# A change to a kernel

A Trainium2 kernel in raw Bass. Each change is traced through the code before it is run; then its result is given, and at the end why.

## The inputs

From the reference program:

~~~python
D_MODEL = 1024
BATCH = 1
SEQ = 256
DEPTH = 2
GRID_W = 64
CTX_LEN = 256
N_MOD = 6
NORM_EPS = 1e-6
NEG_INF = -1e30
ROPE_BASE = 10000.0
Q_BLOCK = 128
A_HEAD_DIM = 64
A_HEADS = D_MODEL // (2 * A_HEAD_DIM)
A_WIDTH = A_HEADS * A_HEAD_DIM
WIN_ROWS_MAX = 8
WIN_COLS = 16
B_WIDTH = D_MODEL // 2
B_CONV = 31
C_WIDTH = D_MODEL // 2
C_CONV = 3
D_QK_DIM = 64
D_V_DIM = 2 * D_QK_DIM
D_HEADS = D_MODEL // (4 * D_QK_DIM)
D_QK_COLS = D_HEADS * 2 * D_QK_DIM
D_WIDTH = D_HEADS * D_V_DIM
EVEN_IN = 3 * A_WIDTH + 2 * B_WIDTH
EVEN_OUT = A_WIDTH + B_WIDTH
ODD_IN = 3 * C_WIDTH + 2 * D_QK_COLS + D_WIDTH
ODD_OUT = C_WIDTH + D_WIDTH
N_GROUPS = 4
EXPERTS_PER_GROUP = 8
N_EXPERTS = N_GROUPS * EXPERTS_PER_GROUP
TOP_K = 2
D_EXPERT = D_MODEL // 4
N_EVEN = (DEPTH + 1) // 2
N_ODD = DEPTH // 2
kernel_name = "hybrid_natten_conformer_shortconv_diffattn_hmoe_dit"
_drawn_inputs = setup_inputs
def setup_inputs(seed: int = 0) -> dict:
    key = jax.random.key(seed)
    ks = iter(jax.random.split(key, 32))
    def nrm(shape, scale):
        return jax.random.normal(next(ks), shape, jnp.float32) * scale
    return {
        "x": nrm((BATCH, SEQ, D_MODEL), 1.0),
        "c": nrm((BATCH, D_MODEL), 1.0),
        "ctx": nrm((BATCH, CTX_LEN, D_MODEL), 1.0),
        "c_ctx": nrm((D_MODEL,), 1.0),
        "w_mod": nrm((DEPTH, D_MODEL, N_MOD * D_MODEL), D_MODEL ** -0.5),
        "b_mod": nrm((DEPTH, N_MOD * D_MODEL), 0.02),
        "norm_mix": 1.0 + nrm((DEPTH, D_MODEL), 0.05),
        "norm_ffn": 1.0 + nrm((DEPTH, D_MODEL), 0.05),
        "norm_final": 1.0 + nrm((D_MODEL,), 0.05),
        "even_w_in": nrm((N_EVEN, D_MODEL, EVEN_IN), D_MODEL ** -0.5),
        "even_w_out": nrm((N_EVEN, EVEN_OUT, D_MODEL), EVEN_OUT ** -0.5),
        "even_rpb": nrm((N_EVEN, A_HEADS, 2 * WIN_ROWS_MAX - 1, 2 * WIN_COLS - 1), 0.02),
        "even_dw": nrm((N_EVEN, B_CONV, B_WIDTH), B_CONV ** -0.5),
        "even_dw_b": nrm((N_EVEN, B_WIDTH), 0.01),
        "even_ln_g": 1.0 + nrm((N_EVEN, B_WIDTH), 0.05),
        "even_ln_b": nrm((N_EVEN, B_WIDTH), 0.01),
        "odd_w_in": nrm((N_ODD, D_MODEL, ODD_IN), D_MODEL ** -0.5),
        "odd_w_out": nrm((N_ODD, ODD_OUT, D_MODEL), ODD_OUT ** -0.5),
        "odd_conv": nrm((N_ODD, C_CONV, C_WIDTH), C_CONV ** -0.5),
        "odd_lambda": nrm((N_ODD, 4, D_QK_DIM), 0.1),
        "odd_subln": 1.0 + nrm((N_ODD, D_V_DIM), 0.05),
        "moe_wg": nrm((DEPTH, D_MODEL, N_GROUPS), D_MODEL ** -0.5),
        "moe_bg": nrm((DEPTH, N_GROUPS), 0.01),
        "moe_we": nrm((DEPTH, D_MODEL, N_EXPERTS), D_MODEL ** -0.5),
        "moe_be": nrm((DEPTH, N_EXPERTS), 0.01),
        "moe_w1": nrm((DEPTH, N_EXPERTS, D_MODEL, D_EXPERT), D_MODEL ** -0.5),
        "moe_w3": nrm((DEPTH, N_EXPERTS, D_MODEL, D_EXPERT), D_MODEL ** -0.5),
        "moe_w2": nrm((DEPTH, N_EXPERTS, D_EXPERT, D_MODEL), D_EXPERT ** -0.5),
    }
def setup_inputs(seed=0):
    import zlib
    import numpy as np
    out = dict(_drawn_inputs(seed))
    spreads = {}
    factors = {'even_rpb': 3.094, 'odd_subln': 2.754}
    for name, (base, spread) in spreads.items():
        noise = np.random.default_rng([zlib.crc32(name.encode()), seed]).standard_normal(out[name].shape)
        drawn = base * np.exp(spread * noise) if base else spread * noise
        out[name] = jnp.asarray(drawn.astype(out[name].dtype))
    for name, factor in factors.items():
        out[name] = (out[name] * factor).astype(out[name].dtype)
    return out
~~~

## The kernel

This version passes the check below. Parts that the changes do not touch are left out, as marked.

~~~python
from contextlib import ExitStack
import numpy as np
import concourse.bass as bass
from concourse import mybir
F32 = mybir.dt.float32
I32 = mybir.dt.int32
F16 = mybir.dt.float16
ALU = mybir.AluOpType
ACT = mybir.ActivationFunctionType
AX = mybir.AxisListType
P = 128
D = 1024
SEQ = 256
CTX = 256
TOK = SEQ + CTX
NCH = D // P
GRID_W = 64
WIN_COLS = 16
EPS = 1e-6
NEG = -1e30
A_HEADS = 8
A_DIM = 64
TAPS = 31
PAD = TAPS // 2
# ... lines 25 to 40 left out
LATENT, CONTEXT = 0, 1
# ... lines 42 to 70 left out
MOD_AFTER = {2 * m + 1: lv for m, lv in enumerate([(0, 5), (1, 0), (1, 1), (1, 3), (1, 4), (1, 5)])}
COL_AFTER = {2: (0, 3), 4: (0, 4)}
EVEN_BLOCKS = [("u", 0, 6), ("g", 0, 8), ("u", 1, 7), ("g", 1, 9), ("q", 0, 0), ("q", 1, 1),
               ("k", 0, 2), ("k", 1, 3), ("v", 0, 4), ("v", 1, 5)]
NORM_ORDER = [(1, 0, 3, 2), (3, 2, 1, 0), (1, 0, 3, 2), (1, 0), (1, 0)]
# ... lines 76 to 78 left out
def psum_plan():
    jobs = []
    def add(name, who, wide=1):
        jobs.append((name, who, wide))
    def transposed(k, *tiles):
        for t in tiles:
            for a in (0, 1):
                add(("hT", k, t, a), "act" if a else "dve")
# ... lines 87 to 93 left out
    def norm_and_logits(l, early):
# ... lines 95 to 99 left out
        add(("out", l, 0, 1), "dve")
        add(("lgT", l, 1), "act")
        for t in early + (1,):
            add(("lg", l, t), "dve")
        by_rows(l, *(early + (1,))[:1])
        transposed(k, 0)
# ... lines 106 to 117 stand in the diff
        for f in (0, 1):
            add((what, b, f), "act")
        if i in MOD_BEHIND:
            add(("mod",) + MOD_BEHIND[i], "dve")
    for n in range(UNITS):
        add(("PT", n), "act", 2)
# ... lines 124 to 129 left out
        if n in MOD_AFTER:
            add(("mod",) + MOD_AFTER[n], "dve")
        if n in COL_AFTER:
            add(("col",) + COL_AFTER[n], "dve")
    add(("OC", 3), "act")
    add(("mean",), "dve")
    add(("mod", 1, 2), "dve")
    add(("col", 1, 1), "dve")
    add(("col", 1, 0), "dve")
# ... lines 139 to 144 left out
    add(("slots", 0, 0), "dve")
    add(("slots", 0, 1), "dve")
    add(("col", 1, 4), "dve")
    add(("col", 1, 3), "dve")
    def stream(s):
# ... lines 150 to 152 left out
        for what, b, ft in CONV_WITH[k]:
            add((what, b, ft), "act" if what == "cc" else "dve")
    stream(LATENT)
    for what, s in (("dq", CONTEXT), ("dk", None)):
# ... lines 157 to 185 left out
    add(("slots", 1, 0), "dve")
    add(("slots", 1, 1), "dve")
    plan, drained, last_of_bank, at = {}, {"act": 0, "dve": 0}, {}, 0
    for n, (name, who, wide) in enumerate(jobs):
        at += at % wide
        banks = [(at + k) % BANKS for k in range(wide)]
        drained[who] += 1
        plan[name] = dict(n=n, bank=banks[0], wide=wide, full=n + 1, who=who, drained=drained[who],
                          before=[last_of_bank[b] for b in banks if b in last_of_bank])
        for b in banks:
            last_of_bank[b] = name
        at += wide
# ... lines 198 to 204 stand in the diff
    return at
EVEN_SLOTS = []
for i in range(len(EVEN_BLOCKS)):
    EVEN_SLOTS.append((("in0", i), 1))
    if i in MOD_BEHIND:
        EVEN_SLOTS.append((("mod",) + MOD_BEHIND[i], 4))
# ... lines 211 to 224 left out
def trunk(nc, A):
    plan = psum_plan()
    at = slots_before()
    ctx = ExitStack()
    with ctx:
# ... lines 230 to 234 left out
        ring = sb("ring", [P, RING, SLOT])
        RH = sb("RH", [P, 4096])
        RT = sb("RT", [P, 4096])
# ... lines 238 to 247 left out
        RM = sb("RM", [P, 2288])
        BIAS = sb("BIAS", [P, 4, 6, 64])
        PR = sb("PR", [P, 2, 512])
        chan = sb("chan", [P, 4, 40])
        cols = sb("cols", [P, 4, 2, 2, 4, 2])
        small = sb("small", [P, 256])
# ... lines 254 to 268 left out
        hT = RT[:, :].rearrange("p (c t) -> p c t", c=NCH)
# ... lines 270 to 272 left out
        PROBS = [PR[:, :, :], G[:, 0, :].rearrange("p (h k) -> p h k", h=2), G[:, 1, :].rearrange("p (h k) -> p h k", h=2)]
# ... lines 274 to 276 left out
        chan_rows = PR[:, 0, :]
        LAMROW = PR[:, 0, 0:256]
        V = RAB[:, 0:2048].rearrange("p (t d) -> p t d", t=4)
        Y = RAB[:, 2048:4096].rearrange("p (c t) -> p c t", c=4)
        DP = RAB[:, 2048:4096].rearrange("p (n k) -> p n k", n=4)
        Z = RM[:, :].rearrange("p (c s t) -> p c s t", c=4, s=2)
# ... lines 283 to 285 left out
        CU = RM[:, 0:4 * (SEQ + 2)].rearrange("p (c t) -> p c t", c=4)
        CC = RM[:, 1032:1032 + 1024].rearrange("p (c t) -> p c t", c=4)
        BIASF = BIAS[:, :, :, :].rearrange("p h j k -> p (h j k)")
        COS, SIN = BIASF[:, 0:SEQ], BIASF[:, SEQ:2 * SEQ]
# ... lines 290 to 306 left out
        sumsq = small[:, 0:20].rearrange("p (k t) -> p k t", k=5)
        root = small[:, 20:40].rearrange("p (k t) -> p k t", k=5)
        rstd = small[:, 40:60].rearrange("p (k t) -> p k t", k=5)
        eps = small[:, 60:61]
        nmax = small[:, 64:96]
        m1 = small[:, 96:97]
        m2 = small[:, 97:98]
        sums = small[:, 100:108]
        rsum = small[:, 112:116]
        lam = small[:, 116:124]
        subln = small[:, 124:125]
        sublns = small[:, 125:126]
        dss = small[:, 128:136]
# ... lines 320 to 325 stand in the diff
            names = "abcd"[:len(shape)]
            return RM[:, at:at + n].rearrange(f"p ({' '.join(names)}) -> p {' '.join(names)}",
                                              **{k: v for k, v in zip(names, shape)})
        logits = temp(0, 4, GROUPS + EXPERTS)
        chosen = RM[:, 144:208].bitcast(F16).rearrange("p (t e) -> p t e", t=4)
# ... lines 331 to 344 left out
        act_drained = sem("act_drained")
        dve_drained = sem("dve_drained")
        landed = [sem(f"landed{i}") for i in range(RING)]
        ring_free = sem("ring_free")
# ... lines 349 to 351 left out
        ld_const, ld_x, ld_ctx, ld_c, ld_bmod, ld_rows, ld_grow, ld_router, ld_lam, ld_rot, ld_final = (
            sem(n) for n in ("ld_const", "ld_x", "ld_ctx", "ld_c", "ld_bmod", "ld_rows", "ld_grow", "ld_router",
# ... lines 354 to 362 left out
        hT_latent, hT_context = sem("hT_latent"), sem("hT_context")
# ... lines 364 to 366 left out
        z_clear = sem("z_clear")
# ... lines 368 to 416 left out
        def hT_drained(eng, k):
            last = NORM_ORDER[k][-1]
            drained(eng, "hT", k, last, 0)
            drained(eng, "hT", k, last, 1)
# ... lines 421 to 424 left out
        def full(eng, *name):
            eng.wait_ge(psum_full, plan[name]["full"])
            return bank_of(name)
        def drained(eng, *name):
            job = plan[name]
            eng.wait_ge(act_drained if job["who"] == "act" else dve_drained, job["drained"])
# ... lines 431 to 443 left out
        def chained(eng, semaphore):
            count = [0]
            def step(ins, wait=True):
                count[0] += 1
                ins.then_inc(semaphore, 1)
# ... lines 449 to 454 left out
        def _(sp):
            sp.dma_start(const[:, :], A["consts"]).then_inc(ld_const, 16)
            slots_filled = [0]
            def load(halves):
# ... lines 459 to 461 left out
                for dst, src in halves(ring[:, n % RING, :]):
                    sp.dma_start(dst, src).then_inc(landed[n % RING], 16)
# ... lines 464 to 473 left out
            def modulation(l, vectors):
                for v in vectors:
                    w = A["w_mod"][l][:, D * v:D * (v + 1)]
                    for i in range(4):
                        def two_chunks(slot):
                            rows = w[512 * (i // 2):512 * (i // 2 + 1), :].rearrange("(p j) n -> p j n", j=4)
                            for r in (0, 1):
                                yield slot[:, D * r:D * (r + 1)], rows[:, 2 * (i % 2) + r, :]
                        load(two_chunks)
            def experts(l):
                base = at[f"moe{l}"]
                assert slots_filled[0] == base
                def weight(slot, landing, i, q, k):
# ... lines 487 to 489 left out
                    for a in (0, 1):
                        if k < 2:
                            src = w[:, 512 * a:512 * (a + 1), :].rearrange("e (p j) n -> p (e j n)", j=4)
                        else:
                            src = w.rearrange("e (p f) n -> p f (e n)", p=P)[:, a, :]
                        sp.dma_start(slot[:, 1024 * a:1024 * (a + 1)], src).then_inc(landing, 16)
# ... lines 496 to 528 left out
                    for q in range(PER_LOOP):
                        in_ring(i, q, 0)
                        in_ring(i, q, 1)
                        in_ring(i, q - 1, 2)
                in_ring(LAST_GROUP, PER_LOOP - 1, 2)
                slots_filled[0] += MOE_SLOTS
# ... lines 535 to 543 stand in the diff
                modulation(l, (v,))
            modulation(1, (2,))
            for b in range(4):
                columns(A["even_w_out"][0], b, rows="tiles")
            experts(0)
            for i, (_, _, b) in enumerate(ODD_BLOCKS):
                if i == 2:
                    sp.wait_ge(y_back[0], 16)
                columns(A["odd_w_in"][0], b, rows="tiles")
            for b in range(4):
                columns(A["odd_w_out"][0], b, rows="tiles")
# ... lines 555 to 557 left out
        def _(pe):
            order = iter(plan)
            used = [0]
            def open_bank(*name):
                assert next(order) == name, name
                for before in plan[name]["before"]:
                    drained(pe, *before)
                return bank_of(name)
            def close(mm):
                mm.then_inc(psum_full, 1)
            free_due = [0]
            def free(k):
                free_due[0] += k
            def freed(mm):
                if free_due[0]:
                    mm.then_inc(ring_free, free_due[0])
                    free_due[0] = 0
            def slot(n):
                pe.wait_ge(landed[n % RING], 32 * (n // RING + 1))
                return ring[:, n % RING, :].rearrange("p (c n) -> p c n", n=BLK)
            def modulation(l, v, first):
                bank = open_bank("mod", l, v)
                pe.wait_ge(c_silu, 1)
                for c in range(NCH):
                    if c % 2 == 0:
                        w = slot(first + c // 2).rearrange("p c n -> p (c n)").rearrange("p (r n) -> p r n", r=2)
                    for j in range(4):
                        mm = pe.matmul(bank[32 * j:32 * j + 32, 0:BLK], csilu[:, c, :], w[:, c % 2, BLK * j:BLK * (j + 1)],
                                       start=(c == 0), stop=(c == NCH - 1))
                        if c == 0 and j == 0:
                            freed(mm)
                close(mm)
                free(4)
            def columns_of(l, v):
                bank = open_bank("col", l, v)
                if v in (1, 4):
                    pe.wait_ge(row_scale, 2 * l + (1 if v == 1 else 2))
                else:
                    drained(pe, "mod", l, v)
                pick = ident.rearrange("p (j k) -> p j k", j=4)[:, :, 0:2]
                for hf in (0, 1):
                    mm = pe.matmul(bank[:, 8 * hf:8 * hf + 8].rearrange("p (j s) -> p j s", j=4),
                                   modrow[:, v, P * hf:P * (hf + 1)], pick, start=True, stop=True)
                    freed(mm)
                close(mm)
            def transpose_tile(k, t):
                pe.wait_ge(x_normed, h_before[k] + NORM_ORDER[k].index(t) + 1)
                for a in (0, 1):
                    bank = open_bank("hT", k, t, a)
                    for j in range(4):
# ... lines 608 to 620 stand in the diff
                        freed(mm)
                return mm
            def by_token(bank, w, tiles, chunk_of):
                for i, t in enumerate(tiles):
                    for c in range(NCH):
                        mm = pe.matmul(bank[:, BLK * i:BLK * (i + 1)], chunk_of(c, t), w[:, c, :],
                                       start=(c == 0), stop=(c == NCH - 1))
                        if c == 0:
                            freed(mm)
                return mm
            def feature_logits(l, t):
                k = 1 + 2 * l
                for a in (0, 1):
                    drained(pe, "hT", k, t, a)
                pe.wait_ge(ld_router, 16 * 6 * (l + 1))
                bank = open_bank("lgT", l, t)
                for c in range(NCH):
                    p = 64 * (c % 2)
                    mm = pe.matmul(bank[p:p + 64, 0:P], WR[:, c, :], hT[:, c, P * t:P * (t + 1)],
                                   start=(c < 2), stop=(c >= NCH - 2))
                    freed(mm)
                close(mm)
            def token_logits(l, t):
                bank = open_bank("lg", l, t)
# ... lines 645 to 648 left out
                close(mm)
            def tile_rows(l, t):
                for a in (0, 1):
                    bank = open_bank("h2", l, t, a)
                    for j in range(4):
                        mm = pe.transpose(bank[:, P * j:P * (j + 1)], hT[:, 4 * a + j, P * t:P * (t + 1)], ident)
                        freed(mm)
                    close(mm)
# ... lines 657 to 710 left out
            def experts(l):
# ... lines 712 to 793 left out
                def used(i, q, ks):
                    first = isinstance(i, int) and i == 0
                    free(sum(not (first and (q, k) in HELD) for k in ks))
# ... lines 797 to 824 left out
                for q in range(PER_LOOP):
                    step(LAST_GROUP, q, c[q], ahead=(q < PER_LOOP - 1))
                Hd(LAST_GROUP, PER_LOOP - 1)
                Dn(LAST_GROUP, PER_LOOP - 1)
                used(LAST_GROUP, PER_LOOP - 1, (2,))
# ... lines 830 to 845 stand in the diff
                drained(pe, "q", ft // 2, ft % 2)
                drained(pe, "k", ft // 2, ft % 2)
                k0 = 0 if qt < 2 else SEQ
                for hh in (0, 1):
                    p = slice(A_DIM * hh, A_DIM * (hh + 1))
                    mm = pe.matmul(bank[:, hh, k0:TOK], QK[p, ft, P * qt:P * (qt + 1)], QK[p, 4 + ft, k0:TOK],
# ... lines 852 to 857 stand in the diff
                w = slot(at["in0", i])
                if what == "v":
                    for tp in (0, 1):
                        bank = open_bank(what, b, tp)
                        close(by_token(bank, w, (2 * tp, 2 * tp + 1), lambda c, t: hT[:, c, P * t:P * (t + 1)]))
# ... lines 863 to 869 stand in the diff
            def probs_T(n):
                bank = open_bank("PT", n)
                pe.wait_ge(probs_ready, n + 1)
                for hh in (0, 1):
                    for kt in range(0 if n % 4 < 2 else 2, 4):
                        mm = pe.transpose(bank[:, hh, P * kt:P * (kt + 1)], PROBS[n % 3][:, hh, P * kt:P * (kt + 1)], ident)
                        freed(mm)
                close(mm)
            def weighted(what, hp):
                bank = open_bank(what, hp)
# ... lines 880 to 886 left out
                for i, kt in enumerate(tiles):
                    for hh in (0, 1):
                        p, h = slice(A_DIM * hh, A_DIM * (hh + 1)), 2 * hp + hh
                        mm = pe.matmul(bank[p, 0:SEQ], V[:, kt, A_DIM * h:A_DIM * (h + 1)], probs[:, hh, i, :],
                                       start=(i == 0), stop=(kt == 3))
                close(mm)
            mods = iter(range(len(MOD_AFTER)))
            for n in range(UNITS):
# ... lines 895 to 901 left out
                if n in MOD_AFTER:
                    modulation(*MOD_AFTER[n], at["mod"] + 4 * next(mods))
# ... lines 904 to 907 left out
            pe.wait_ge(conv_step, 4 * TAPS)
# ... lines 909 to 944 left out
            def stream_T(s):
                banks = [open_bank("xT", s, i) for i in range(4)]
                for t in (2 * s + 1, 2 * s):
                    pe.wait_ge(x_normed, h_before[2] + NORM_ORDER[2].index(t) + 1)
# ... lines 949 to 980 left out
            def projected(what, b):
                w = slot(in1[what, b])
                tok = SEQ if what == "dq" else TOK
                for ft in (0, 1):
                    bank = open_bank(what, b, ft)
                    first = b == 0 and ft == 0
                    close(by_feature(bank[:, 0:tok], w, ft, hT[:, :, 0:tok],
                                     stream=(LATENT if what == "dq" else CONTEXT) if first else None))
# ... lines 989 to 1034 left out
            w = [slot(at["out1"] + b) for b in range(4)]
# ... lines 1036 to 1039 left out
            for g in (0, 1):
                bank = open_bank("DT", g)
# ... lines 1042 to 1044 left out
                close(mm)
            drained(pe, "DT", 1)
            def mixed_half(t, h):
                open_bank("out", 1, t, h)
                close(out_of(banks[t, h], dT, range(4, NCH), w, t, h))
                if t == 0:
                    free(2)
# ... lines 1052 to 1059 left out
        def _(act):
            step = chained(act, act_step)
            def drain(out, bank, func=ACT.Copy, **kw):
                act.activation(out, bank, func, **kw).then_inc(act_drained, 1)
            for s, name in ((LATENT, "c"), (CONTEXT, "c_ctx")):
                src = A[name][0] if name == "c" else A[name]
# ... lines 1066 to 1076 stand in the diff
                    act.dma_start(modrow[s:P:32, v, :], bias[v]).then_inc(ld_bias1[v], 16)
                    if v in (1, 4):
                        name = "norm_mix" if v == 1 else "norm_ffn"
                        act.dma_start(grow[s:P:32, v // 4, :],
                                      A[name][1].rearrange("(j n) -> j n", n=BLK)).then_inc(ld_bias1[v], 16)
            def store_gate(l, v):
                drained(act, "mod", l, v)
                for s in (LATENT, CONTEXT)[:2 - l]:
                    act.dma_start(gate_row[l, v][s, :].rearrange("(j n) -> j n", n=BLK),
                                  modrow[s:P:32, v, :]).then_inc(gate_stored[l, v], 16)
            def router_weights(l):
                for a in (0, 1):
                    half = slice(512 * a, 512 * (a + 1))
                    act.dma_start(WR[:, 4 * a:4 * a + 4, 0:GROUPS],
                                  A["moe_wg"][l, half, :].rearrange("(c p) n -> p c n", p=P)).then_inc(ld_router, 16)
                    act.dma_start(WR[:, 4 * a:4 * a + 4, GROUPS:GROUPS + EXPERTS],
                                  A["moe_we"][l, half, :].rearrange("(c p) n -> p c n", p=P)).then_inc(ld_router, 16)
                act.dma_start(RB[:, 0:GROUPS], A["moe_bg"][l:l + 1, :].broadcast_to([P, GROUPS])).then_inc(ld_router, 16)
                act.dma_start(RB[:, GROUPS:], A["moe_be"][l:l + 1, :].broadcast_to([P, EXPERTS])).then_inc(ld_router, 16)
            def position_bias(h):
                rpb = A["even_rpb"]
                rows, cols = rpb.shape[2:]
                for half, row in ((0, 5), (1, 4)):
                    src = bass.AP(rpb.tensor, (h * rows + row) * cols + WIN_COLS - GRID_W,
                                  [[1, GRID_W], [cols, 6], [1, GRID_W]])
                    act.dma_start(BIAS[64 * half:64 * half + 64, h % 4, :, :], src).then_inc(ld_bias[h % 4], 16)
            act.wait_ge(zeroed, 1)
            for s in (LATENT, CONTEXT):
                act.dma_start(modrow[s:P:32, :, :],
                              A["b_mod"][0].rearrange("(v j n) -> j v n", j=4, n=BLK)).then_inc(ld_bmod, 16)
                for k, name in enumerate(("norm_mix", "norm_ffn")):
                    act.dma_start(grow[s:P:32, k, :], A[name][0].rearrange("(j n) -> j n", n=BLK)).then_inc(ld_bmod, 16)
# ... lines 1109 to 1116 left out
            def norm_tile(k, i):
# ... lines 1118 to 1125 left out
                act.activation(root[:, k, t:t + 1], sumsq[:, k, t:t + 1], ACT.Sqrt,
                               scale=1.0 / D, bias=eps).then_inc(norm_root, 1)
            def squares_of(l, t, h):
# ... lines 1129 to 1135 left out
                else:
                    act.activation(root[:, 1 + 2 * l, t:t + 1], part[:, 1:2], ACT.Sqrt,
                                   scale=1.0 / D, bias=part[:, 2:3]).then_inc(norm_root, 1)
# ... lines 1139 to 1147 left out
            def combine_pair(l, first):
                tiles = TILE_ORDER[tiles_of[l]][first:first + 2]
                for t in tiles:
                    act.wait_ge(y_back[t], 16 * (l + 1))
                    act.activation(back[t][:, 0:D], back[t][:, 0:D], ACT.Identity,
                                   scale=topw[:, t, 0:1]).then_inc(y_scaled, 1)
                for i in (first, first + 1):
                    norm_tile(2 * l + 2, i)
            def stream_T(s):
                for i in (1, 3):
                    bank = full(act, "xT", s, i)
                    for r in (0, 1):
                        ins = act.activation(hT[:, 2 * i + r, SEQ * s:SEQ * (s + 1)], bank[:, SEQ * r:SEQ * (r + 1)], ACT.Identity,
                                             scale=cols[:, 2, 1, r, i, s:s + 1], bias=cols[:, 2, 0, r, i, s:s + 1])
                    ins.then_inc(act_drained, 1)
            def rows_reversed(x):
                return x.rearrange("p (r t) -> p r t", t=GRID_W)[:, :, ::-1]
            def transposed(k):
                for t in NORM_ORDER[k]:
                    bank = full(act, "hT", k, t, 1)
                    drain(hT[:, 4:8, P * t:P * (t + 1)], bank.rearrange("p (j t) -> p j t", j=4))
            def modulated(l, t):
                k, s = 1 + 2 * l, t // 2
                bank = full(act, "hT", k, t, 1)
                drained(act, "col", l, 3)
                drained(act, "col", l, 4)
                for j in range(4):
                    c = 4 + j
                    ins = act.activation(hT[:, c, P * t:P * (t + 1)], bank[:, P * j:P * (j + 1)], ACT.Identity,
                                         scale=cols[:, k, 1, c % 2, c // 2, s:s + 1], bias=cols[:, k, 0, c % 2, c // 2, s:s + 1])
                ins.then_inc(act_drained, 1)
# ... lines 1179 to 1203 left out
            def experts(l):
# ... lines 1205 to 1247 left out
                    for q in range(PER_LOOP):
                        one(i, q, c[q])
                c = extra_counts(act, l, LAST_GROUP)
                for q in range(PER_LOOP):
                    one(LAST_GROUP, q, c[q], ahead=(q < PER_LOOP - 1))
# ... lines 1253 to 1270 stand in the diff
                keys = slice(0 if n % 4 < 2 else SEQ, TOK)
                for hh in (0, 1):
                    ins = act.activation(PROBS[n % 3][:, hh, keys], bank[:, hh, keys], ACT.Exp, bias=nmax[:, 2 * n + hh:2 * n + hh + 1],
                                         accum_out=sums[:, 2 * (n % 4) + hh:2 * (n % 4) + hh + 1])
                ins.then_inc(act_drained, 1)
# ... lines 1276 to 1282 stand in the diff
                        exps(n)
                for f in (0, 1):
                    if what == "u":
                        bank = full(act, what, b, f)
                        drain(Z[:, 2 * b + f, :, PAD:PAD + SEQ], bank.rearrange("p (s t) -> p s t", s=2))
# ... lines 1288 to 1293 left out
                    elif what == "q":
                        bank = full(act, what, b, f)
                        act.activation(rows_reversed(QK[:, 2 * b + f, 0:SEQ]), bank[:, 0:SEQ].rearrange("p (r t) -> p r t", t=GRID_W),
                                       ACT.Copy, scale=A_DIM ** -0.5)
                        drain(QK[:, 2 * b + f, SEQ:TOK], bank[:, SEQ:TOK], scale=A_DIM ** -0.5)
# ... lines 1299 to 1303 left out
            def head_outputs(what, hp):
                bank = full(act, what, hp)[:, 0:SEQ]
                if what == "OL":
                    drain(rows_reversed(aT[:, hp, 0:SEQ]), bank.rearrange("p (r t) -> p r t", t=GRID_W))
                else:
                    drain(aT[:, hp, SEQ:TOK], bank)
# ... lines 1310 to 1312 left out
            act.wait_ge(conv_step, 4 * TAPS)
            for n in range(UNITS):
# ... lines 1315 to 1322 left out
                else:
                    drain(PTC[:, :, :, P * (qt - 2):P * (qt - 1)], bank[:, :, SEQ:TOK].rearrange("p h (k q) -> p h k q", k=2))
# ... lines 1325 to 1330 left out
                if n == 3:
                    drained(act, "col", 0, 3)
                    bias_row(3)
                    store_gate(0, 5)
                if n == 5:
                    drained(act, "col", 0, 4)
# ... lines 1337 to 1348 left out
            drain(SD, full(act, "var"), ACT.Sqrt, scale=1.0 / 512, bias=eps)
            for ct in range(4):
                act.wait_ge(ln_scaled, ct + 1)
                act.activation(Y[:, ct, :], Y[:, ct, :], ACT.Silu, scale=chan[:, ct, 32:33],
                               bias=chan[:, ct, 33:34]).then_inc(b_ready, 1)
# ... lines 1354 to 1363 left out
            act.dma_start(BIASF[:, 0:512], A["rotary"]).then_inc(ld_rot, 16)
            act.dma_start(LAMROW, A["odd_lambda"].rearrange("o a b -> o (a b)").broadcast_to([P, 256])).then_inc(ld_lam, 16)
# ... lines 1366 to 1374 left out
            def diff_exps(n):
                act.wait_ge(max_ready, UNITS + n + 1)
                for m in (0, 1):
                    drain(DP[:, 2 * (n % 2) + m, :], ps[:, plan["DS", n, m]["bank"], :], ACT.Exp,
                          bias=nmax[:, 2 * n + m:2 * n + m + 1], accum_out=sums[:, 2 * (n % 4) + m:2 * (n % 4) + m + 1])
            def conv_halves(n):
                for what, b, ft in CONV_WITH[n]:
                    if what == "cc":
                        drain(CC[:, 2 * b + ft, :], full(act, what, b, ft)[:, 0:SEQ])
            for b in (0, 1):
                for f in (0, 1):
                    drain(DQ[:, 2 * b + f, :], full(act, "dq", b, f)[:, 0:SEQ], scale=64 ** -0.5)
# ... lines 1387 to 1409 left out
            act.activation(droot, dss, ACT.Sqrt, scale=1.0 / P, bias=eps).then_inc(o_root, 1)
            for g in (0, 1):
                drain(dT[:, 2 * g:2 * g + 2, :], full(act, "DT", g).rearrange("p (h q) -> p h q", h=2), ACT.Identity, scale=sublns)
# ... lines 1413 to 1417 left out
            act.dma_start(GF, A["norm_final"].rearrange("(o d) -> o d", o=1).broadcast_to([P, D])).then_inc(ld_final, 16)
# ... lines 1419 to 1421 left out
            for i, t in enumerate(TILE_ORDER[2]):
                act.wait_ge(final_ready, i + 1)
                act.dma_start(A["out"][0, P * t:P * (t + 1), :], H[:, t, :]).then_inc(stored, 16)
        @block.vector
        def _(dve):
            step = chained(dve, dve_step)
            def done(ins):
                ins.then_inc(dve_drained, 1)
            step(dve.memset(eps, EPS))
            dve.memset(csilu[:, :, :], 0.0).then_inc(dve_zeroed, 1)
# ... lines 1432 to 1439 stand in the diff
                    dve.wait_ge(ld_bmod, 96)
                else:
                    dve.wait_ge(ld_bias1[v], 64 if v in (1, 4) else 32)
                done(dve.tensor_tensor(modrow[:, v, :], bank[:, 0:BLK], modrow[:, v, :], ALU.add))
                if v in (1, 4):
                    drained(dve, "mod", l, v)
                    dve.scalar_tensor_tensor(out=modrow[:, v, :], in0=modrow[:, v, :], scalar=1.0,
                                             in1=grow[:, v // 4, :], op0=ALU.add, op1=ALU.mult).then_inc(row_scale, 1)
            def normed_tile(k, t):
                dve.wait_ge(norm_root, h_before[k] + NORM_ORDER[k].index(t) + 1)
                step(dve.reciprocal(rstd[:, k, t:t + 1], root[:, k, t:t + 1]))
                dve.tensor_scalar(H[:, t, :], X[:, t, :], rstd[:, k, t:t + 1], None, ALU.mult).then_inc(x_normed, 1)
            def final_tile(t):
                dve.wait_ge(norm_root, h_before[4] + NORM_ORDER[4].index(t) + 1)
# ... lines 1454 to 1457 left out
            def transposed(k):
                for t in NORM_ORDER[k]:
                    bank = full(dve, "hT", k, t, 0)
                    done(dve.tensor_copy(hT[:, 0:4, P * t:P * (t + 1)], bank.rearrange("p (j t) -> p j t", j=4)))
            def modulated(l, t):
                k, s = 1 + 2 * l, t // 2
                bank = full(dve, "hT", k, t, 0)
                drained(dve, "col", l, 3)
                drained(dve, "col", l, 4)
                for c in range(4):
                    ins = dve.tensor_scalar(hT[:, c, P * t:P * (t + 1)], bank[:, P * c:P * (c + 1)],
                                            cols[:, k, 1, c % 2, c // 2, s:s + 1], cols[:, k, 0, c % 2, c // 2, s:s + 1],
                                            ALU.mult, ALU.add)
                done(ins)
            def gated_half(l, t, h):
                i = 2 * NORM_ORDER[1 + 2 * l].index(t) + h
# ... lines 1474 to 1502 left out
            def route(l):
# ... lines 1504 to 1579 left out
                drained(dve, "slots", l, 1)
# ... lines 1581 to 1622 left out
            def combine_pair(l, first):
                for i in (first, first + 1):
# ... lines 1625 to 1634 left out
            def stream_T(s):
                for i in (0, 2):
                    bank = full(dve, "xT", s, i)
                    for r in (0, 1):
                        ins = dve.tensor_scalar(hT[:, 2 * i + r, SEQ * s:SEQ * (s + 1)], bank[:, SEQ * r:SEQ * (r + 1)],
                                                cols[:, 2, 1, r, i, s:s + 1], cols[:, 2, 0, r, i, s:s + 1], ALU.mult, ALU.add)
                    done(ins)
            def columns_of(l, v):
                done(dve.tensor_copy(cols[:, 2 * l + v // 3, v % 3, :, :, :].rearrange("p h j s -> p (h j s)"),
                                     full(dve, "col", l, v)[:, 0:16]))
            for t in NORM_ORDER[0]:
                normed_tile(0, t)
# ... lines 1647 to 1660 stand in the diff
                if k == 0:
                    return dve.tensor_scalar(out, z, chan[:, ct, 0:1], chan[:, ct, TAPS:TAPS + 1], ALU.mult, ALU.add)
                return dve.scalar_tensor_tensor(out=out, in0=z, scalar=chan[:, ct, k:k + 1], in1=out,
                                                op0=ALU.mult, op1=ALU.add)
            for pair in (0, 1):
                dve.wait_ge(gated_in, 2 * pair + 2)
                for k in range(TAPS):
                    for i in (0, 1):
                        if k:
                            dve.wait_ge(conv_step, 2 * (TAPS * pair + k - 1) + i + 1)
                        tap(2 * pair + i, k).then_inc(conv_step, 1)
                modulation(0, 2 + pair)
            def maxima(n):
# ... lines 1674 to 1677 left out
                if qt < 2:
                    dve.wait_ge(bias_ready, 2 * ft + 2)
                    start, slot = (2 - 2 * qt) * GRID_W, 2 * (ft % 2)
                    bias = BIAS[:, slot:slot + 2, :, :].rearrange("p h j k -> p h (j k)")[:, :, start:start + SEQ]
                    step(dve.tensor_tensor(bank[:, :, 0:SEQ], bank[:, :, 0:SEQ], bias, ALU.add))
                step(dve.tensor_reduce(small[:, 96:98], bank[:, :, 0 if qt < 2 else SEQ:TOK], AX.X, ALU.max))
                dve.tensor_scalar(nmax[:, 2 * n:2 * n + 2], small[:, 96:98], -1.0, None, ALU.mult).then_inc(max_ready, 1)
            def normalise(n):
                drained(dve, "S", n)
                probs = PROBS[n % 3][:, :, 0 if n % 4 < 2 else SEQ:TOK]
# ... lines 1688 to 1694 left out
            modulation(0, 4)
# ... lines 1696 to 1706 left out
            for ct in range(4):
                ins = dve.scalar_tensor_tensor(out=Y[:, ct, :], in0=bank, scalar=-1.0 / 512, in1=Y[:, ct, :],
                                               op0=ALU.mult, op1=ALU.add)
                ins.then_inc(centred, 1)
# ... lines 1711 to 1754 left out
            def diff_maxima(n):
# ... lines 1756 to 1759 left out
                dve.tensor_scalar(nmax[:, 2 * n:2 * n + 2], small[:, 96:98], -1.0, None, ALU.mult).then_inc(max_ready, 1)
                dve.wait_ge(max_ready, UNITS + n + 1)
            def diff_normalise(n):
# ... lines 1763 to 1765 left out
                k, first, second = 2 * (n % 4), DP[:, 2 * (n % 2), :], DP[:, 2 * (n % 2) + 1, :]
# ... lines 1767 to 1834 left out
        def _(pool):
# ... lines 1836 to 1839 left out
            pool.memset(RM[:, :], 0.0).then_inc(z_clear, 1)
            def mask(h):
                pool.wait_ge(ld_bias[h % 4], 32 * (h // 4 + 1))
                for half in (0, 1):
# ... lines 1844 to 1847 left out
                    ins = pool.affine_select(out=hi, in_=hi, compare_op=ALU.is_ge, fill=NEG, base=54,
# ... lines 1849 to 1851 left out
                    else:
                        ins.then_inc(bias_ready, 1)
# ... lines 1854 to 1856 left out
            def experts(l):
                n0 = EXPERTS * l
                pool.wait_ge(h_stored, 16 * (4 if l == 0 else 6))
                drained(pool, "slots", l, 0)
                def gather(i, q):
# ... lines 1862 to 1865 left out
                    col = idx[:, 0, 0, e:e + 1] if isinstance(e, int) else idx[:, 0, 0, bass.ds(e, 1)]
                    pool.tensor_copy(GIDX[q % 4], col).then_inc(gidx_ready, 1)
# ... lines 1868 to 1872 left out
                def scatter(i, q):
# ... lines 1874 to 1876 left out
                    col = idx[:, 0, 1, e:e + 1] if isinstance(e, int) else idx[:, 0, 1, bass.ds(e, 1)]
                    pool.tensor_copy(SIDX[b], col).then_inc(sidx_ready, 1)
# ... lines 1879 to 1976 left out
~~~

## The check

Each version is built for the chip and then run in the instruction-level simulator with its race detector on. The run must end, and the outputs must be finite and agree with the reference within bounds. A version can fail by a data race, a semaphore race, a deadlock, NaN or inf, wrong values, a read of memory that it has not written, or a refusal by the build. The simulator fills memory that was never written with NaN and refuses most reads of bytes that still belong to an earlier tile. The race detector takes semaphore waits and drains, with what follows from them, as order. Queue order serves between TensorE's matmuls and transposes, except in the row-tile case below; on another engine it does not order a compute instruction's write after an earlier compute instruction's read, whatever the distance. It also counts as data races, when nothing orders them, two engines on one PSUM bank and 32-partition quadrant, reads included; two matmuls from different row tiles of one tiling mode into one bank and quadrant; and two Pool instructions in which different Q7 cores both read or both write the same 16 partitions, the cores being counted from each operand's start partition. A wait on an engine's compute instruction covers its earlier compute instructions. Most reads of SBUF or PSUM bytes last written under another tensor's name are refused, padding included.

## Change 1, to the kernel above

~~~diff
--- before.py
+++ after.py
@@ -106,12 +106,18 @@
         add(("lgT", l, 0), "act")
         add(("lg", l, 0), "dve")
         by_rows(l, *(early + (1,))[1:], 0)
-    add(("chan",), "dve")
     transposed(0, *NORM_ORDER[0])
     for v in (1, 0):
         add(("mod", 0, v), "dve")
         add(("col", 0, v), "dve")
+        if v == 1:
+            for f in (0, 1):
+                add(("u", 0, f), "act")
+    add(("shift",), "dve")
+    add(("chan",), "dve")
     for i, (what, b, _) in enumerate(EVEN_BLOCKS):
+        if i == 0:
+            continue
         if (what, b) == ("v", 0):
             for n in range(S_AHEAD):
                 add(("S", n), "act", 2)
@@ -198,7 +204,7 @@
     return plan
 def slots_before():
     at, n = {}, 0
-    for name, slots in (("mod0a", 8), *EVEN_SLOTS, ("mod", 24), ("mod12", 4), ("out0", 4),
+    for name, slots in (("mod01", 4), EVEN_SLOTS[0], ("mod00", 4), *EVEN_SLOTS[1:], ("mod", 24), ("mod12", 4), ("out0", 4),
                         ("moe0", MOE_SLOTS), ("in1", 12), ("out1", 4), ("moe1", MOE_SLOTS)):
         at[name] = n
         n += slots
@@ -320,6 +326,7 @@
         droot = small[:, 136:144]
         drstd = small[:, 144:152]
         topw = small[:, 152:160].rearrange("p (t k) -> p t k", t=4)
+        first_shift = small[:, 208:212]
         sumsq_parts = small[:, 176:208].rearrange("p (l t b) -> p l t b", l=2, t=4)
         def temp(at, *shape):
             n = int(np.prod(shape))
@@ -535,9 +542,11 @@
                 load_gate(sp, l, 5)
             sp.dma_start(X[:, 0:2, :], A["x"][0].rearrange("(t p) d -> p t d", p=P)).then_inc(ld_x, 16)
             sp.dma_start(X[:, 2:4, :], A["ctx"][0].rearrange("(t p) d -> p t d", p=P)).then_inc(ld_ctx, 16)
-            modulation(0, (1, 0))
+            modulation(0, (1,))
             for i, (_, _, b) in enumerate(EVEN_BLOCKS):
                 columns(A["even_w_in"][0], b, rows="tiles")
+                if i == 0:
+                    modulation(0, (0,))
                 if i in MOD_BEHIND:
                     modulation(MOD_BEHIND[i][0], MOD_BEHIND[i][1:])
             for l, v in MOD_AFTER.values():
@@ -608,13 +617,13 @@
                         mm = pe.transpose(bank[:, P * j:P * (j + 1)], H[:, t, 512 * a + P * j:512 * a + P * (j + 1)], ident)
                         freed(mm)
                     close(mm)
-            def by_feature(bank, w, ft, moving, modulated=False, stream=None):
+            def by_feature(bank, w, ft, moving, modulated=None, stream=None):
                 for c in range(NCH):
                     if stream is not None and c % 2 == 0:
                         drained(pe, "xT", stream, c // 2)
-                    if modulated:
-                        pe.wait_ge(hT_latent, c + 1)
-                        pe.wait_ge(hT_context, c + 1)
+                    if modulated is not None:
+                        pe.wait_ge(hT_latent, NCH * modulated + c + 1)
+                        pe.wait_ge(hT_context, NCH * modulated + c + 1)
                     mm = pe.matmul(bank, w[:, c, P * ft:P * (ft + 1)], moving[:, c, :],
                                    start=(c == 0), stop=(c == NCH - 1))
                     if c == 0:
@@ -830,16 +839,31 @@
                 pe.wait_ge(y_ready, n0 + EXPERTS)
                 pe.wait_ge(x_y_ready, pe.snap(extras))
             pe.wait_ge(ld_const, 16)
+            for t in NORM_ORDER[0]:
+                transpose_tile(0, t)
+            modulation(0, 1, at["mod01"])
+            columns_of(0, 1)
+            first_w = slot(at["in0", 0])
+            for ft in (0, 1):
+                bank = open_bank("u", 0, ft)
+                close(by_feature(bank, first_w, ft, hT, modulated=0 if ft == 0 else None))
+            modulation(0, 0, at["mod00"])
+            columns_of(0, 0)
+            bank = open_bank("shift")
+            drained(pe, "col", 0, 0)
+            for ft in (0, 1):
+                for c in range(NCH):
+                    mm = pe.matmul(bank[:, 2 * ft:2 * ft + 2], first_w[:, c, P * ft:P * (ft + 1)],
+                                   cols[:, 0, 0, c % 2, c // 2, :], start=(c == 0), stop=(c == NCH - 1))
+                    freed(mm)
+            close(mm)
+            free(1)
             bank = open_bank("chan")
             pe.wait_ge(ld_rows, 16 * 5)
             for c in range(4):
                 mm = pe.transpose(bank[:, 40 * c:40 * c + 37], chan_rows[0:37, P * c:P * (c + 1)], ident[0:37, 0:37])
+                freed(mm)
             close(mm)
-            for t in NORM_ORDER[0]:
-                transpose_tile(0, t)
-            for i, v in enumerate((1, 0)):
-                modulation(0, v, at["mod0a"] + 4 * i)
-                columns_of(0, v)
             def scores(n):
                 ft, qt = n // 4, n % 4
                 bank = open_bank("S", n)
@@ -852,6 +876,8 @@
                                    start=True, stop=True)
                 close(mm)
             for i, (what, b, _) in enumerate(EVEN_BLOCKS):
+                if i == 0:
+                    continue
                 if (what, b) == ("v", 0):
                     for n in range(S_AHEAD):
                         scores(n)
@@ -863,7 +889,7 @@
                 else:
                     for ft in (0, 1):
                         bank = open_bank(what, b, ft)
-                        close(by_feature(bank, w, ft, hT, modulated=(i == 0 and ft == 0)))
+                        close(by_feature(bank, w, ft, hT, modulated=1 if i == 1 and ft == 0 else None))
                 free(1)
                 if i in MOD_BEHIND:
                     modulation(*MOD_BEHIND[i], at[("mod",) + MOD_BEHIND[i]])
@@ -1066,11 +1092,6 @@
                 for a in (0, 1):
                     act.dma_start(craw[:, s, 4 * a:4 * a + 4],
                                   src[512 * a:512 * (a + 1)].rearrange("(p j) -> p j", j=4)).then_inc(ld_c, 16)
-            at_row = 0
-            for name, n in (("even_dw", TAPS), ("even_dw_b", 1), ("even_ln_g", 1), ("even_ln_b", 1), ("odd_conv", 3)):
-                src = A[name][0] if n > 1 else A[name]
-                act.dma_start(chan_rows[at_row:at_row + n, :], src).then_inc(ld_rows, 16)
-                at_row += n
             def bias_row(v):
                 bias = A["b_mod"][1].rearrange("(v j n) -> v j n", j=4, n=BLK)
                 for s in (LATENT, CONTEXT):
@@ -1253,18 +1274,35 @@
                 copy_y(LAST_GROUP, PER_LOOP - 1)
             norm(0)
             transposed(0)
-            drained(act, "col", 0, 0)
+            drained(act, "col", 0, 1)
             hT_drained(act, 0)
             for c in range(NCH):
-                j, hf = c // 2, c % 2
                 act.activation(hT[:, c, SEQ:TOK], hT[:, c, SEQ:TOK], ACT.Identity,
-                               scale=cols[:, 0, 1, hf, j, CONTEXT:CONTEXT + 1],
-                               bias=cols[:, 0, 0, hf, j, CONTEXT:CONTEXT + 1]).then_inc(hT_context, 1)
+                               scale=cols[:, 0, 1, c % 2, c // 2, CONTEXT:CONTEXT + 1]).then_inc(hT_context, 1)
+            at_row = 0
+            for name, n in (("even_dw", TAPS), ("even_dw_b", 1), ("even_ln_g", 1), ("even_ln_b", 1), ("odd_conv", 3)):
+                src = A[name][0] if n > 1 else A[name]
+                act.dma_start(chan_rows[at_row:at_row + n, :], src).then_inc(ld_rows, 16)
+                at_row += n
+            for f in (0, 1):
+                full(act, "u", 0, f)
+            drained(act, "col", 0, 0)
+            act.wait_ge(hT_context, NCH)
+            for c in range(NCH):
+                act.activation(hT[:, c, SEQ:TOK], hT[:, c, SEQ:TOK], ACT.Identity,
+                               bias=cols[:, 0, 0, c % 2, c // 2, CONTEXT:CONTEXT + 1]).then_inc(hT_context, 1)
+            act.wait_ge(z_clear, 1)
+            drained(act, "shift")
+            for f in (0, 1):
+                bank = full(act, "u", 0, f)
+                for s in (LATENT, CONTEXT):
+                    ins = act.activation(Z[:, f, s, PAD:PAD + SEQ], bank[:, SEQ * s:SEQ * (s + 1)], ACT.Identity,
+                                         bias=first_shift[:, 2 * f + s:2 * f + s + 1])
+                ins.then_inc(act_drained, 1)
             for h in range(4):
                 position_bias(h)
             router_weights(0)
             act.dma_start(subln, A["odd_subln"].rearrange("o p -> p o")).then_inc(ld_lam, 16)
-            act.wait_ge(z_clear, 1)
             def exps(n):
                 act.wait_ge(max_ready, n + 1)
                 bank = bank_of(("S", n))
@@ -1276,7 +1314,7 @@
                 if n % 4 == 1 and n // 4 < 2:
                     for hh in (0, 1):
                         position_bias(2 * (n // 4) + 4 + hh)
-            for what, b, _ in EVEN_BLOCKS:
+            for what, b, _ in EVEN_BLOCKS[1:]:
                 if (what, b) == ("v", 0):
                     act.wait_ge(gated_in, 4)
                     for n in range(S_AHEAD):
@@ -1432,8 +1470,6 @@
             dve.wait_ge(ld_const, 16)
             step(dve.tensor_copy(zero_one[:, 0, :], const[:, C_TRI:C_TRI + P]), wait=False)
             step(dve.tensor_copy(zero_one[:, 1, :], ones))
-            bank = full(dve, "chan")[:, 0:160].rearrange("p (c k) -> p c k", c=4)
-            done(dve.tensor_copy(chan[:, :, 0:37], bank[:, :, 0:37]))
             def modulation(l, v):
                 bank = full(dve, "mod", l, v)
                 if l == 0:
@@ -1647,14 +1683,23 @@
             transposed(0)
             modulation(0, 1)
             columns_of(0, 1)
+            hT_drained(dve, 0)
+            drained(dve, "col", 0, 1)
+            for c in range(NCH):
+                dve.tensor_scalar(hT[:, c, 0:SEQ], hT[:, c, 0:SEQ], cols[:, 0, 1, c % 2, c // 2, LATENT:LATENT + 1],
+                                  None, ALU.mult).then_inc(hT_latent, 1)
             modulation(0, 0)
             columns_of(0, 0)
-            hT_drained(dve, 0)
+            for f in (0, 1):
+                full(dve, "u", 0, f)
             drained(dve, "col", 0, 0)
+            dve.wait_ge(hT_latent, NCH)
             for c in range(NCH):
-                j, hf = c // 2, c % 2
-                dve.tensor_scalar(hT[:, c, 0:SEQ], hT[:, c, 0:SEQ], cols[:, 0, 1, hf, j, LATENT:LATENT + 1],
-                                  cols[:, 0, 0, hf, j, LATENT:LATENT + 1], ALU.mult, ALU.add).then_inc(hT_latent, 1)
+                dve.tensor_scalar(hT[:, c, 0:SEQ], hT[:, c, 0:SEQ], cols[:, 0, 0, c % 2, c // 2, LATENT:LATENT + 1],
+                                  None, ALU.add).then_inc(hT_latent, 1)
+            done(dve.tensor_copy(first_shift, full(dve, "shift")[:, 0:4]))
+            bank = full(dve, "chan")[:, 0:160].rearrange("p (c k) -> p c k", c=4)
+            done(dve.tensor_copy(chan[:, :, 0:37], bank[:, :, 0:37]))
             def tap(ct, k):
                 out = Y[:, ct, :].rearrange("p (s t) -> p s t", s=2)
                 z = Z[:, ct, :, k:k + SEQ]
~~~

### Trace

1. The hunks in order.
 - `psum_plan`: `chan` moves after `col 0 0`. `u 0 f` (act) goes after `col 0 1`, and a new job `shift` (dve) is added. Block 0 is skipped in the loop.
 - `slots_before`: ring order becomes `mod01` (4), `in0,0` (1), `mod00` (4), then the rest.
 - `first_shift = small[:, 208:212]` is new.
 - SP: loads follow the new ring order.
 - PE `by_feature`: thresholds become `NCH * modulated + c + 1`.
 - PE prologue: transposes, mod 1, col 1, `u 0` from `first_w`, mod 0, col 0, `shift`, `free(1)`, `chan`. Block 0 is skipped, and block 1 uses `modulated=1`.
 - ACT: the `chan_rows` DMAs move later. hT context is scaled, then shifted. Z is written with a `first_shift` bias, and the block loop starts at 1.
 - DVE: the `chan` copy moves from the start to just before the taps. hT latent is scaled, then shifted.

2. Does the PE order match the plan? The plan gives eight `hT` jobs, `mod 0 1`, `col 0 1`, `u 0 0`, `u 0 1`, `mod 0 0`, `col 0 0`, `shift`, `chan`. The PE opens exactly these in this order. DVE drains run hT ×4, mod, col, mod, col, shift, chan; ACT drains run hT ×4, u, u. Both agree with the plan's per-engine counts. Whether `MOD_BEHIND` has key 0 is on a line left out.

3. Do the new waits cycle? `u 0 0` waits for `hT_latent` and `hT_context` from 1 to 8, which the scale loops raise after `col 0 1`. DVE then drains mod 0 and col 0, waits for both `u` banks full, and adds the shift, raising `hT_latent` to 16. ACT issues the five row DMAs before it waits for the `u` banks, so `ld_rows` 80 can be reached. `drained(act, "shift")` needs the DVE copy, which waits only on PE's `shift`. PE's `shift` waits only for `col 0 0`. No cycle appears.

4. Are the values right? The first block yields W^T(h·scale), and `shift` yields W^T·shift. Its moving operand `cols[:, 0, 0, c % 2, c // 2, :]` is [128, 2], one column per stream, into bank columns 0:2 and 2:4. ACT adds `first_shift[:, 2f+s]` to stream s. For block 1, c=0 waits for 9 and c=7 for 16, so it reads fully modulated hT. The second `start` in the shift bank clears bits over the bank, but the Trainium skill's PSUM page says data stays, and ft 0's group is closed by then. The algebra holds.

5. Is the overwrite of hT ordered after the `u` reads? Both engines call `full` on `u 0 0` and `u 0 1`, whose last matmuls carry `psum_full`. They also wait for their own scale loops (`hT_latent` 8, `hT_context` 8). Closed by those waits. The Z write waits for `z_clear` and for `shift` drained, so `first_shift` is written first.

6. The ring. Suspicion: can slot 4 be refilled while `shift` still needs it? `first_w = slot(at["in0", 0])` is ring slot n=4; `mod00` is n=5..8. PE runs `modulation(0, 1)` and then `free(4)`, and the first matmul of `columns_of(0, 1)` raises `ring_free` to 4. The `u` matmuls add nothing. `modulation(0, 0)` ends with `free(4)`, and the first matmul of `columns_of(0, 0)` raises `ring_free` to 8. Only afterwards do the sixteen `shift` matmuls read `first_w`, and the `free(1)` for slot 4 comes after them.

7. `ring_free` is a bare count, and releases are now out of ring order: the count 8 stands for slots 0-3 and 5-8, while slot 4 is live. The load body's wait is among the lines left out. If it waits for n - RING + 1 releases, as a counted ring would, the refill of slot 4 (n = 4 + RING) needs 5 and passes at 8. The SP DMA then writes `ring[:, 4, :]` with nothing ordering it after the `shift` matmuls. Nothing printed holds the refill back, but the exact wait is unseen.

8. The moved `chan` copy, on printed lines. Formerly it came before `modulation` and `columns_of`, and later DVE waits such as `drained(dve, "col", 0, 0)` had a higher dve count and so covered it. Now `done(dve.tensor_copy(chan[:, :, 0:37], ...))` is the last DVE instruction before the taps. The next DVE lines are `dve.wait_ge(gated_in, 2 * pair + 2)` and `tap(0, 0)`, which reads `chan[:, ct, 0:1]` and `chan[:, ct, TAPS:TAPS + 1]` as pointer scalars.

9. Does `gated_in` ≥ 2 imply the copy has finished? It follows the first `g` block. PE's `g 0 0` waits for `hT_latent` 9..16, raised before the `shift` and `chan` copies. ACT waits for `shift` drained, one dve count short of `chan`. With eight banks, `g 0 0` is job 16 and reuses the bank of `mod 0 1` (job 8), and `g 0 1` that of `col 0 1`; neither needs `chan` drained. PE's `chan` transposes precede `g`, but that proves the bank is full, not that DVE has copied it. No printed path orders the copy's completion before the first tap.

10. Is DVE queue order enough? The Trainium skill's VectorE page says the pipeline drain does not make a same-engine read-after-write safe, and reports a per-partition scalar read stale by the next op when no semaphore stands between. The wait that does stand here counts another event. The taps' write-then-read of `chan` is therefore unordered; the exact increments of `gated_in` are on lines left out.

11. Remaining places. `first_shift` occupies 208:212 of 256, past `sumsq_parts` ending at 208; no printed name overlaps it. `chan_rows` lies in `PR`, whose next user comes after PE consumed `chan`.

12. Forecast: the arithmetic, drain counts and waits across engines hold, but two orders are missing: the ring's slot 4 is counted as released before `shift` reads it, and the `chan` copy lost the later DVE waits that covered it before the taps. Both are unordered accesses to SBUF, independent of the data. A data race is the expected first failure.

Verdict before the run: it fails with a data race (chance of passing: 8 in 100).

### Result

The version failed with a data race.

~~~text
RaceCondition: Single-core race (core 0)
READ(ring) without proper synchronization with prior op WRITE(ring) that updates landed4 to 48, but this READ only waited on landed4 >= 32. The prior op is SDMA packets on HWDGE queue of SP (qSPDynamicHW) engines 0,1,2,3,4,5,6,7,8,9,10,11,12,13,14,15 (#35 on engine 0).
Prior Instruction I-92 :  SP DMACopy wait:S[ring_free]>=5 out=[dt.float32@ring_set+8192:[[24576, 128], [1, 1024]]] in=[dt.float32@in_w_mod_set+3160064:[[24576, 128], [1, 1024]]] queue=qSPDynamicHW mode=Copy oob_is_err=True cce_op=AluOpType.bypass single_packet=False ant_dge_precooked=True  update:S[landed4]+=16
Current Instruction I-860 :  PE Matmult wait:S[dve_drained]>=8 out=[dt.float32@ps_set+3072:[[4096, 128], [1, 2]]] in=[dt.float32@cols_set:[[128, 128], [1, 2]], dt.float32@ring_set+8192:[[24576, 128], [1, 128]]] start_tensor_calc=True stop_tensor_calc=False tile_size=(128, 128) tile_position=(0, 0) 
~~~

## Trying a fix

Steps 6 and 7 found this. I-92 refills slot 4 (`ring_set+8192`) at `ring_free` >= 5, and I-860, a `shift` matmul that waited for `landed4` >= 32, reads it. The count must stay at 4 until `shift` ends. Steps 8 to 10's `chan` read needs its own wait too.

~~~diff
--- before.py
+++ after.py
@@ -849,4 +849,5 @@
                 close(by_feature(bank, first_w, ft, hT, modulated=0 if ft == 0 else None))
             modulation(0, 0, at["mod00"])
+            free(-4)
             columns_of(0, 0)
             bank = open_bank("shift")
@@ -858,5 +859,5 @@
                     freed(mm)
             close(mm)
-            free(1)
+            free(5)
             bank = open_bank("chan")
             pe.wait_ge(ld_rows, 16 * 5)
@@ -1701,4 +1702,5 @@
             bank = full(dve, "chan")[:, 0:160].rearrange("p (c k) -> p c k", c=4)
             done(dve.tensor_copy(chan[:, :, 0:37], bank[:, :, 0:37]))
+            drained(dve, "chan")
             def tap(ct, k):
                 out = Y[:, ct, :].rearrange("p (s t) -> p s t", s=2)
~~~

`ring_free` stays at 4 through `shift`; the first `chan` transpose then adds 5 and makes 9, so slot 4 is refilled only after its last read. The slots needed until then are 0 to 8, which fit in the twelve that a 24576-element row holds, so no deadlock should come. The wait on `chan` is for a DVE copy already issued. A further race hidden on left-out lines, such as a user of `small` past 208, is the main risk. Chance of passing: 85 in 100.

The patched version passed the check.

The run confirms that the two mends together pass the check; the patched version was not run on a chip. The patch cures the ring fault by withholding the release of the four `mod00` slots until the first `chan` transpose. That gives up early refills: slots 5 to 7 now wait for `shift`, and for `ld_rows` as well. `drained(dve, "chan")` mends the other place, but no run tested that line alone, so its need is not proven.

## Why change 1 failed

The rule is from the code: `ring_free` counts releases without naming a slot, so the count that a refill waits for must not be reachable before that refill's own slot is released, unless something else orders the refill after the slot's last read. One increment may release several slots at once, as the patch does with 5. Before the change each block's slot was released right after its own matmuls, in load order, and no later slot's release could stand in for it. TensorE matmuls complete in program order, by the Trainium skill's TensorE page, so a release posted after `shift` covers its reads.

A chip could be harmed too: the code lets a DMA overwrite weights that PE has yet to read.

The trace in hindsight. Steps 6 and 7 decided it. Step 7 left the load's wait open as n - RING + 1; the message settles it, with RING 12. Steps 8 to 10 named a second fault, the `chan` copy before the taps; they rested partly on the left-out increments of `gated_in`. The message does not report it. The patched version adds `drained(dve, "chan")`, so it lacks that gap; no run of a version with only the ring repaired is shown.

To carry over. When a change keeps one slot of a counted ring in use past later slots, recount the release semaphore at each refill, since a bare count can be met by later slots' releases.
